# A change to a kernel

A Trainium2 kernel in Tile. Each change is traced through the code before it is run; then its result is given, and at the end why.

## The inputs

From the reference program:

~~~python
D_MODEL = 1024
BATCH = 1
SEQ = 1024
DEPTH = 1
CHUNK = 64
D_MIX = 2 * D_MODEL
SSD_WIDTH = D_MIX // 2
SSD_HEAD_DIM = 64
SSD_HEADS = SSD_WIDTH // SSD_HEAD_DIM
SSD_GROUPS = 2
SSD_HPG = SSD_HEADS // SSD_GROUPS
SSD_STATE = 128
SSD_CONV = 4
SSD_CONV_CH = SSD_WIDTH + 2 * SSD_GROUPS * SSD_STATE
SC_WIDTH = D_MIX - SSD_WIDTH
SC_GROUP_DIM = 64
SC_GROUPS = SC_WIDTH // SC_GROUP_DIM
SC_CONV = 3
IN_COLS = SSD_WIDTH + SSD_CONV_CH + SSD_HEADS + 3 * SC_WIDTH
N_EXPERT_GROUPS = 4
EXPERTS_PER_GROUP = 8
N_EXPERTS = N_EXPERT_GROUPS * EXPERTS_PER_GROUP
TOP_K_IN_GROUP = 2
D_FF_EXPERT = D_MODEL // 2
EXPERT_BLOCK = 128
EPS = 1e-6
kernel_name = "hymba_ssd_shortconv_hiermoe_layer"
_drawn_inputs = setup_inputs
def setup_inputs(seed: int = 0) -> dict:
    key = jax.random.key(seed)
    ks = jax.random.split(key, 24)
    f32 = jnp.float32
    def nrm(k, shape, scale):
        return jax.random.normal(k, shape, f32) * scale
    x = nrm(ks[0], (BATCH, SEQ, D_MODEL), 1.0)
    norm_mix = 1.0 + nrm(ks[1], (DEPTH, D_MODEL), 0.02)
    w_in = nrm(ks[2], (DEPTH, D_MODEL, IN_COLS), D_MODEL ** -0.5)
    ssd_conv_w = nrm(ks[3], (DEPTH, SSD_CONV, SSD_CONV_CH), SSD_CONV ** -0.5)
    ssd_conv_b = nrm(ks[4], (DEPTH, SSD_CONV_CH), 0.01)
    dt0 = jnp.exp(jax.random.uniform(ks[5], (DEPTH, SSD_HEADS), f32,
                                     minval=math.log(1e-3), maxval=math.log(1e-1)))
    dt_bias = dt0 + jnp.log(-jnp.expm1(-dt0))
    a_log = jnp.log(jax.random.uniform(ks[6], (DEPTH, SSD_HEADS), f32, minval=1.0, maxval=16.0))
    d_skip = 1.0 + nrm(ks[7], (DEPTH, SSD_HEADS), 0.1)
    ssd_norm = 1.0 + nrm(ks[8], (DEPTH, SSD_WIDTH), 0.02)
    sc_conv_w = nrm(ks[9], (DEPTH, SC_CONV, SC_WIDTH), SC_CONV ** -0.5)
    sc_norm = 1.0 + nrm(ks[10], (DEPTH, SC_WIDTH), 0.02)
    w_out = nrm(ks[11], (DEPTH, D_MIX, D_MODEL), D_MIX ** -0.5)
    norm_ffn = 1.0 + nrm(ks[12], (DEPTH, D_MODEL), 0.02)
    w_router_group = nrm(ks[13], (DEPTH, D_MODEL, N_EXPERT_GROUPS), D_MODEL ** -0.5)
    w_router_expert = nrm(ks[14], (DEPTH, N_EXPERT_GROUPS, D_MODEL, EXPERTS_PER_GROUP), D_MODEL ** -0.5)
    w_gate = nrm(ks[15], (DEPTH, N_EXPERTS, D_MODEL, D_FF_EXPERT), D_MODEL ** -0.5)
    w_up = nrm(ks[16], (DEPTH, N_EXPERTS, D_MODEL, D_FF_EXPERT), D_MODEL ** -0.5)
    w_down = nrm(ks[17], (DEPTH, N_EXPERTS, D_FF_EXPERT, D_MODEL), D_FF_EXPERT ** -0.5)
    final_norm = 1.0 + nrm(ks[18], (D_MODEL,), 0.02)
    return {"x": x, "norm_mix": norm_mix, "w_in": w_in, "ssd_conv_w": ssd_conv_w,
            "ssd_conv_b": ssd_conv_b, "dt_bias": dt_bias, "a_log": a_log, "d_skip": d_skip,
            "ssd_norm": ssd_norm, "sc_conv_w": sc_conv_w, "sc_norm": sc_norm, "w_out": w_out,
            "norm_ffn": norm_ffn, "w_router_group": w_router_group,
            "w_router_expert": w_router_expert, "w_gate": w_gate, "w_up": w_up,
            "w_down": w_down, "final_norm": final_norm}
def setup_inputs(seed=0):
    import zlib
    import numpy as np
    out = dict(_drawn_inputs(seed))
    spreads = {}
    factors = {'ssd_conv_b': 4.485,
     'ssd_norm': 2.924,
     'sc_norm': 2.709,
     'norm_ffn': 2.813,
     'final_norm': 2.902}
    for name, (base, spread) in spreads.items():
        noise = np.random.default_rng([zlib.crc32(name.encode()), seed]).standard_normal(out[name].shape)
        drawn = base * np.exp(spread * noise) if base else spread * noise
        out[name] = __import__('jax').numpy.asarray(drawn.astype(out[name].dtype))
    for name, factor in factors.items():
        out[name] = (out[name] * factor).astype(out[name].dtype)
    return out
~~~

## The kernel

This version passes the check below. Parts that the changes do not touch are left out, as marked.

~~~python
from contextlib import ExitStack
import concourse.bass as bass
import concourse.tile as tile
from concourse import mybir
from concourse._compat import with_exitstack
F32 = mybir.dt.float32
FR = mybir.dt.float32r
BF = mybir.dt.bfloat16
I32 = mybir.dt.int32
AF = mybir.ActivationFunctionType
OP = mybir.AluOpType
AX = mybir.AxisListType
P = 128
T = 1024
D = 1024
TB = 512
NT = 4
KD = D // P
H = 16
HP = 64
NE = 32
NG = 4
EG = 8
FF = 512
CAP = 96
NX = T * 2 // CAP
EPS = 1e-6
BIG = 1e30
FAR = 2048.0
@with_exitstack
def layer(ctx: ExitStack, tc: tile.TileContext, x, norm_mix, w_in, ssd_conv_w, ssd_conv_b, dt_bias,
          a_log, d_skip, ssd_norm, sc_conv_w, sc_norm, w_out, norm_ffn, w_router_group,
# ... lines 33 to 36 left out
    cst = ctx.enter_context(tc.tile_pool(name="cst", bufs=1))
    rg = ctx.enter_context(tc.tile_pool(name="rg", bufs=1))
    tk = ctx.enter_context(tc.tile_pool(name="tk", bufs=4))
    ps = ctx.enter_context(tc.tile_pool(name="ps", bufs=1, space=bass.MemoryType.PSUM))
    dr = ctx.enter_context(tc.tile_pool(name="dr", bufs=1, space=bass.MemoryType.DRAM))
    ctx.enter_context(tc.manual_schedule())
    def C(shape, name, dt=F32):
        return cst.tile(shape, dt, name=name)
    def region(tag, shape, dt=F32):
        return rg.tile(shape, dt, name=tag, tag=tag)
    def temp():
        return tk.tile([P, 512], F32, name="tk")
    def junk():
        return tk.tile([P, D], BF, name="junk", tag="tk")
    def acc_bank():
        return ps.tile([P, 512], F32, name="acc", bufs=4)
    def sd_bank():
        return ps.tile([P, 512], F32, name="sd", bufs=3)
    def sm_bank():
        return ps.tile([P, 512], F32, name="sm")
    def row_bcast(ap, n, parts=P):
        return bass.AP(tensor=ap.tensor, offset=ap.offset, ap=[[0, parts], [1, n]])
    def rows_of(t):
        return bass.IndirectOffsetOnAxis(ap=t, axis=0)
    act, dve, pe, pool, sp = nc.scalar, nc.vector, nc.tensor, nc.gpsimd, nc.sync
    def copy_a(o, i, scale=1.0):
        act.activation(o, i, AF.Copy, scale=scale)
    def stt(o, a, s, b, op0, op1):
        dve.scalar_tensor_tensor(o, a, s, b, op0=op0, op1=op1)
    def tt(o, a, b, op):
        dve.tensor_tensor(o, a, b, op=op)
    def inv_root(o, i, n):
        act.activation(o, i, AF.Sqrt, bias=eps[:o.shape[0]], scale=1.0 / n)
        dve.reciprocal(o, o)
    acT_d = dr.tile([2 * 64, P], F32, name="acT_d")
    rb_d = dr.tile([2 * 16, TB], F32, name="rb_d")
    hg_d = dr.tile([T, D], F32, name="hg_d")
    acc_d = dr.tile([T, D], F32, name="acc_d")
    X = {}
    def load_x(h, tag):
        t = region(tag, [P, NT, D])
        for i in range(NT):
            sp.dma_start(t[:, i], x[h * TB + i * P:h * TB + (i + 1) * P, :])
        return t
# ... lines 81 to 86 left out
    WR = region("WR", [P, 2, 2048])
    W = [region(f"W{i}", [P, 2, 1024], FR) for i in range(4)]
    blocks, loads = [], []
    def add_blocks(kind, h, js, w, c0, r0):
        for j in js:
            if kind == "dt" or j % 2 == 0:
                loads.append((w[r0:r0 + D, c0 + j * P:c0 + j * P + (P if kind == "dt" else 2 * P)], KD))
            blocks.append((kind, h, j, len(loads) - 1, 0 if kind == "dt" else j % 2))
# ... lines 95 to 107 left out
    NB = len(blocks)
    HB = NB // 2
    def load_w(s):
        if s < len(loads):
            src, k = loads[s]
            n = k * src.shape[1]
            sp.dma_start(WR[:, s % 2, 0:n].rearrange("p (k c) -> p k c", k=k), src.rearrange("(k p) c -> p k c", p=P))
    def raw_w(b):
        kind, _, _, s, c = blocks[b]
        if kind == "z":
            return WR[:, s % 2, c * 1024:(c + 1) * 1024]
        if kind == "dt":
            return WR[:, s % 2, 0:1024].rearrange("p (k c) -> p k c", k=KD)[:, :, 0:H]
        return WR[:, s % 2].rearrange("p (k c) -> p k c", k=KD)[:, :, c * P:(c + 1) * P]
    def split_w(b, copy=copy_a):
        if b < NB:
            kind = blocks[b][0]
            o = [W[b % 4][:, i] for i in range(2)]
            if kind == "dt":
                v = o[0].rearrange("p (k c) -> p k c", k=KD)
                o = [v[:, :, 0:H], v[:, :, H:2 * H]]
            elif kind != "z":
                o = [t.rearrange("p (k c) -> p k c", k=KD) for t in o]
            copy(o[0], raw_w(b))
            tt(o[1], raw_w(b), o[0].bitcast(F32), OP.subtract)
# ... lines 133 to 137 left out
    jp = tk.tile([P, P], I32, name="jp", tag="tk")
    pool.iota(jp, pattern=[[1, P]], base=0, channel_multiplier=-1)
    ident = C([P, P], "ident")
    dve.tensor_scalar(ident, jp, 0.0, None, op0=OP.is_equal)
# ... lines 142 to 162 left out
    S = C([P, D], "S")
# ... lines 164 to 169 left out
    ssx = C([P, 9], "ssx")
    rsx = C([P, 9], "rsx")
# ... lines 172 to 176 left out
    g2 = C([P, D], "g2")
    lg = C([P, NT, 36], "lg")
    pc = C([P, 116], "pc")
    def PC(i):
        return pc[:, i:i + 1]
    def prep_stats(h, i, o=None):
        act.activation(junk() if o is None else o, X[h][:, i], AF.Square, accum_out=ssx[:, h * 4 + i:h * 4 + i + 1])
    def prep_root(h, a, b):
        s = slice(h * 4 + a, h * 4 + b)
        inv_root(rsx[:, s], ssx[:, s], D)
    def prep_scale(h, i):
        dve.tensor_scalar(X[h][:, i], X[h][:, i], rsx[:, h * 4 + i:h * 4 + i + 1], None, op0=OP.mult)
    def halves(o, k, pt, scale):
        copy_a(o[:, 0, k], pt, scale=scale)
        stt(o[:, 1, k], pt, scale, o[:, 0, k].bitcast(F32), OP.mult, OP.subtract)
    def transpose_in(src, k, o, scale):
        pt = sd_bank()
        for i in range(NT):
            pe.transpose(pt[:, i * P:(i + 1) * P], src[:, i, k * P:(k + 1) * P], ident)
        halves(o, k, pt, scale)
    XT, XB, Y, SC, SCT, SST = {}, {}, {}, {}, {}, {}
    TA_IN = ("TA", "TB")
    todo, U = {}, {}
    def at(n, f, *a):
        todo.setdefault(n, []).append((f, a))
    def mm_block(o, b, t, start, stop):
        w = W[b % 4].rearrange("p s (k c) -> p s k c", k=KD)
        for k in range(KD):
            pe.matmul(o, w[:, 0, k], t[:, 0, k], start=start and k == 0, stop=False)
            pe.matmul(o, w[:, 0, k], t[:, 1, k], start=False, stop=False)
            pe.matmul(o, w[:, 1, k], t[:, 0, k], start=False, stop=stop and k == KD - 1)
    def mm_dt(o, b, t, k):
        w = W[b % 4][:, 0].rearrange("p (k c) -> p k c", k=KD)[:, k, 0:2 * H]
        for s in range(2):
            pe.matmul(o[0:2 * H, :], w, t[:, s, k], start=k == 0 and s == 0, stop=k == KD - 1 and s == 1)
    def mm_z(o, b, t, u):
        w = W[b % 4].rearrange("p s (k c) -> p s k c", k=2)
        for i in range(NT):
            c = slice(i * P, (i + 1) * P)
            for q in range(2):
                k = 2 * u + q
                pe.matmul(o[i], t[:, 0, k, c], w[:, 0, q], start=k == 0, stop=False)
                pe.matmul(o[i], t[:, 0, k, c], w[:, 1, q], start=False, stop=False)
                pe.matmul(o[i], t[:, 1, k, c], w[:, 0, q], start=False, stop=k == KD - 1)
    pt = sd_bank()
# ... lines 222 to 242 left out
    def dt_post(h, j, pt):
        U["dt"] = temp()
        dve.tensor_copy(U["dt"][0:2 * H, :], pt[0:2 * H, :])
    def dt_turn(h):
        t = U.pop("dt")
        pt = sd_bank()
        for i in range(NT):
            pe.transpose(pt[:, i * 2 * H:(i + 1) * 2 * H], t[0:2 * H, i * P:(i + 1) * P], ident[0:2 * H, 0:2 * H])
        dt_soft(h, pt)
    def b64(t):
        return t[:, None, :].to_broadcast([P, NT, H])
    def v64(t):
        return t.rearrange("p (c h) -> p c h", c=NT)
# ... lines 256 to 279 left out
    CUM = {}
    def cum_mm(h):
        pt = CUM[h] = sd_bank()
        pe.matmul(pt[:, 0:64], upper, adt, start=True, stop=True)
        pe.matmul(pt[:, 64:128], ones, adt, start=True, stop=True)
        pe.matmul(pt[0:64, 128:256], adt, upper, start=True, stop=True)
    def cum_out(h):
        pt = CUM.pop(h)
        acT = temp()[0:64, 0:P]
        dve.tensor_copy(acT, pt[0:64, 128:256])
        pool.dma_start(acT_d[h * 64:(h + 1) * 64, :], acT)
        dve.tensor_copy(ac, pt[:, 0:64])
        tt(wdt, pt[:, 64:128], ac, OP.subtract)
        act.activation(eac, pt[:, 0:64], AF.Exp)
        act.activation(dec, pt[:, 64:128], AF.Exp)
        act.activation(wdt, wdt, AF.Exp)
        tt(wdt, wdt, dtt, OP.mult)
    def xbc_post(h, i, pt):
        o = XB[h][:, i]
        def w(q):
            return PC(8 + q * 12 + i)
        act.activation(o, pt, AF.Identity, bias=PC(56 + i), scale=w(3))
# ... lines 302 to 309 left out
    LATE = []
    def xbc_silu():
        while LATE:
            o = LATE.pop()
            act.activation(o, o, AF.Silu)
    CSB = {}
    def c_post(h, j, pt):
        CSB[j] = temp()
        copy_a(CSB[j], pt)
    def v_post(h, j, pt):
        t = U["cv"][:, j % 2]
        if h == 1:
            dve.tensor_copy(t[:, 0:2], schist[:, j])
        tt(t[:, 2:], pt, CSB.pop(j), OP.mult)
        if h == 0:
            dve.tensor_copy(schist[:, j], t[:, TB:])
        copy_a(SC[h][:, j], t[:, 2:], scale=PC(92 + j))
        stt(SC[h][:, j], t[:, 1:TB + 1], PC(84 + j), SC[h][:, j], OP.mult, OP.add)
        stt(SC[h][:, j], t[:, 0:TB], PC(76 + j), SC[h][:, j], OP.mult, OP.add)
    SQ, SUM = {}, {}
    def parts(t):
        hi, lo = (tk.tile([P, 512], FR, name="part", tag="tk") for _ in range(2))
        copy_a(hi, t)
        tt(lo, t, hi.bitcast(F32), OP.subtract)
        return hi, lo
    def b_post(h, j, pt):
        tt(SC[h][:, j], SC[h][:, j], pt, OP.mult)
        act.activation(pt, SC[h][:, j], AF.Square)
        SQ[j] = parts(pt)
    def sc_sum(h, j):
        if j == 0:
            SUM[h] = sm_bank()
        for s, q in enumerate(SQ.pop(j)):
            pe.matmul(SUM[h][0:16, :], selw[:, j * 16:(j + 1) * 16], q, start=j == 0 and s == 0, stop=j == 7 and s == 1)
    RB = {}
    def sc_root(h):
        gs = temp()[0:16, :]
        inv_root(gs, SUM.pop(h)[0:16, :], 64)
        pool.dma_start(rb_d[h * 16:(h + 1) * 16, :], gs)
        RB[h] = region("P1", [P, KD, TB])
        for s in range(2):
            src = rb_d[h * 16 + s:h * 16 + s + 1, :]
            pool.dma_start(RB[h][s * 64:(s + 1) * 64],
                           bass.AP(tensor=src.tensor, offset=src.offset, ap=[[0, 64], [2 * TB, KD], [1, TB]]))
    def sc_norm_out(h, js):
        if js[0] == 0:
            SCT[h] = region(TA_IN[1 - h], [P, 2, KD, TB], FR)
        for j in js:
            o = SC[h][:, j]
            stt(o, o, PC(100 + j), RB[h][:, j], OP.mult, OP.mult)
            copy_a(SCT[h][:, 0, j], o)
        for j in js:
            tt(SCT[h][:, 1, j], SC[h][:, j], SCT[h][:, 0, j].bitcast(F32), OP.subtract)
    def ssd_seg_load(h, u):
        c, g = divmod(u, 2)
        src = acT_d[h * 64 + c * 16 + g * 8:h * 64 + c * 16 + g * 8 + 8, :]
        pool.dma_start(U["seg"][:, u % 3], row_bcast(src, 8 * P).rearrange("p (h l) -> p h l", h=8))
    def hd(t):
        return t.rearrange("p (h d) -> p h d", h=8)
    def per_head(t, c, g):
        a = t[:, c * H + g * 8:c * H + g * 8 + 8]
        return a[:, :, None].to_broadcast([P, 8, HP])
    def ssd_t(h, u):
        c, g = divmod(u, 2)
        cs = slice(c * P, (c + 1) * P)
        pt, pb = sd_bank(), sd_bank()
        for i in range(4):
            pe.transpose(pt[:, i * P:(i + 1) * P], XB[h][:, g * 4 + i, cs], ident)
        pe.transpose(pb[:, 0:P], XB[h][:, 8 + g, cs], ident)
        pe.matmul(pb[:, P:2 * P], XB[h][:, 8 + g, cs], XB[h][:, 10 + g, cs], start=True, stop=True)
        U["t", u] = pt, pb
    def ssd_decay(h, u):
        c, g = divmod(u, 2)
        seg = U["seg"][:, u % 3]
        for r in range(8):
            k = c * H + g * 8 + r
            act.activation(seg[:, r], seg[:, r], AF.Relu, bias=ac[:, k:k + 1], scale=-1.0)
        act.activation(seg, seg, AF.Exp, scale=-1.0)
    def ssd_e(h, u):
        c, g = divmod(u, 2)
        pt, pb = U.pop(("t", u))
        w = U["xw"][:, u % 2]
        seg = U["seg"][:, u % 3]
        tt(U["CB"][:, u % 2], pb[:, P:2 * P], upper, OP.mult)
        copy_a(U["Bt"][:, u % 2], pb[:, 0:P])
        tt(seg, seg, U["CB"][:, u % 2][:, None, :].to_broadcast([P, 8, P]), OP.mult)
        tt(hd(w[:, 0]), hd(pt), per_head(dtt, c, g), OP.mult)
        tt(hd(w[:, 1]), hd(pt), per_head(wdt, c, g), OP.mult)
        tt(hd(w[:, 2]), hd(pt), dsk[:, g * 8:g * 8 + 8][:, :, None].to_broadcast([P, 8, HP]), OP.mult)
# ... lines 399 to 430 left out
    def z_post(h, j, pt):
        if j % 4 == 3:
            for i in range(NT):
                zs = temp()
                act.activation(zs, pt[i], AF.Silu)
                y = Y[h][:, i, j // 4 * 512:(j // 4 + 1) * 512]
                tt(y, y, zs, OP.mult)
    def y_stats(h, g):
        sq = junk()
        for i in range(NT):
            act.activation(sq[:, :512], Y[h][:, i, g * 512:(g + 1) * 512], AF.Square,
                           accum_out=ssz[:, g * 4 + i:g * 4 + i + 1])
    def y_norm(h):
        inv_root(rsz, ssz, 512)
        for g in range(2):
            for i in range(NT):
                y = Y[h][:, i, g * 512:(g + 1) * 512]
                dve.tensor_scalar(y, y, rsz[:, g * 4 + i:g * 4 + i + 1], None, op0=OP.mult)
    def silu_ready():
        act.activation(root, eps, AF.Silu)
    def y_out(h, ks):
        if ks[0] == 0:
            SST[h] = region(TA_IN[h], [P, 2, KD, TB], FR)
        for k in ks:
            transpose_in(Y[h], k, SST[h], PC(68 + k))
    OUT, HT, LG, XR = {}, {}, {}, {}
    def o_room(h):
        U["ring"] = region("P2", [P, 8, 512])
    def ring(kind, j):
        o, n = ((0, 1), (1, 3), (4, 2), (6, 2))[kind]
        return U["ring"][:, o + j % n]
    def rows(t):
        return t.rearrange("p (i c) -> p i c", i=NT)
    def dram_cols(t, h, j):
        return t[h * TB:(h + 1) * TB, j * P:(j + 1) * P].rearrange("(i p) c -> p i c", p=P)
    def x_load(h, j):
        sp.dma_start(rows(ring(0, j)), dram_cols(x, h, j))
    def x_turn(h, j):
        pt = sd_bank()
        xr = ring(0, j)
        for i in range(NT):
            pe.transpose(pt[:, i * P:(i + 1) * P], xr[:, i * P:(i + 1) * P], ident)
        copy_a(ring(1, j), pt)
    def o_post(h, j, pt):
        tt(ring(1, j), ring(1, j), pt, OP.add)
        if not (h == 1 and j == KD - 1):
            HT[j] = parts(ring(1, j))
    def h_logits(h, j):
        if j == 0:
            LG[h] = sm_bank()
        for s, q in enumerate(HT.pop(j)):
            pe.matmul(LG[h][0:72, :], wr2[:, j], q, start=j == 0 and s == 0, stop=j == KD - 1 - h and s == 1)
    def h_diag():
        dve.tensor_scalar(S[:, 0:P], ident, PC(108 + KD - 1), None, op0=OP.mult)
    def h_turn_last():
        ht = ring(1, KD - 1)
        pt = [sd_bank(), sd_bank()]
        for o, m in zip(pt, (S[:, 0:P], ident)):
            for i in range(NT):
                c = slice(i * P, (i + 1) * P)
                if m is ident:
                    pe.transpose(o[:, c], ht[:, c], ident)
                else:
                    pe.matmul(o[:, c], ht[:, c], m, start=True, stop=True)
        for o, t, d in zip(pt, (ring(0, 0), ring(3, KD - 1)), (hg_d, acc_d)):
            copy_a(t, o)
            sp.dma_start(dram_cols(d, 1, KD - 1), rows(t))
    def h_turn(h, j):
        pt = sd_bank()
        ht = ring(1, j)
        for i in range(NT):
            pe.transpose(pt[:, i * P:(i + 1) * P], ht[:, i * P:(i + 1) * P], ident)
        c = slice(j * P, (j + 1) * P)
        tt(rows(ring(2, j)), rows(pt), g2[:, None, c].to_broadcast([P, NT, P]), OP.mult)
        copy_a(ring(3, j), pt)
        sp.dma_start(dram_cols(hg_d, h, j), rows(ring(2, j)))
        sp.dma_start(dram_cols(acc_d, h, j), rows(ring(3, j)))
    def h_stats(h, j):
        sq = junk()
        for i in range(NT):
            act.activation(sq[:, :P], ring(3, j)[:, i * P:(i + 1) * P], AF.Square,
                           accum_out=ssh[:, i, j:j + 1])
    def h_root(h):
        s = slice(h * 4, h * 4 + 4)
        dve.tensor_reduce(rsh[:, s, None], ssh, axis=AX.X, op=OP.add)
        inv_root(rsh[:, s], rsh[:, s], D)
    def h_rows(h):
        U["lgT"] = temp()[0:72, :]
        copy_a(U["lgT"], LG.pop(h)[0:72, :])
    def h_cols_last():
        pt = sd_bank()
        for i in range(NT):
            pe.matmul(pt[:, i * 36:(i + 1) * 36], ring(1, KD - 1)[:, i * P:(i + 1) * P], R["wr7"], start=True, stop=True)
        tt(lg, lg, pt[:, 0:NT * 36].rearrange("p (i e) -> p i e", i=NT), OP.add)
    def h_cols(h):
        pt = sd_bank()
        for i in range(NT):
            pe.transpose(pt[:, i * 72:(i + 1) * 72], U["lgT"][:, i * P:(i + 1) * P], ident[0:72, 0:72])
        v = pt[:, 0:NT * 72].rearrange("p (i e) -> p i e", i=NT)
        dve.tensor_copy(lg, v[:, :, 0:36])
        tt(lg, lg, v[:, :, 36:72], OP.add)
    R = {}
    def route_load():
        R["val"] = C([P, NT, 2, 2, NE], "val")
        wr = R["wr"] = R["val"].rearrange("p i k a e -> p (i k a e)")[:, 0:KD * 36].rearrange("p (k e) -> p k e", k=KD)
        for o, n, src in ((0, NG, w_router_group[0]),) + tuple(
                (NG + EG * g, EG, w_router_expert[0, g]) for g in range(NG)):
            pool.dma_start(wr[:, :, o:o + n], src.rearrange("(k p) e -> p k e", p=P))
        pool.dma_start(g2, row_bcast(norm_ffn, D))
    def route_const():
        R["onesb"] = C([P, P], "onesb", BF)
        pool.memset(R["onesb"], 1.0)
        ii = tk.tile([P, P], I32, name="ii", tag="tk")
        pool.iota(ii, pattern=[[1, P]], base=0, channel_multiplier=0)
        R["slot"] = C([P, P], "slot")
        dve.tensor_copy(R["slot"], ii)
        R["rev"] = C([P, NE], "rev")
        dve.tensor_scalar(R["rev"], R["slot"][:, :NE], -1.0, float(NE), op0=OP.mult, op1=OP.add)
        it = C([P, 8], "it", I32)
        pool.iota(it, pattern=[[P, 8]], base=1, channel_multiplier=1)
        R["tok"] = C([P, 8], "tok")
        dve.tensor_copy(R["tok"], it)
        R["E"] = C([P, 8, 2, NE], "E", BF)
        R["M"] = C([P, 8, NE], "M", BF)
        R["M0"] = C([P, NE], "M0", BF)
        R["gate"] = C([P, 8, 2], "gate")
        R["pos"] = C([P, 8, 2], "pos")
        R["tab"] = C([CAP, 3, NE], "tab")
        R["idx"] = C([CAP, NE], "idx", I32)
        R["tmp"] = C([P, NT, NE], "tmp")
        R["lem"] = C([P, NT, NE], "lem")
        R["others"] = C([P, NT, NG], "others")
        R["tokv"] = C([P, NT, 2, NE], "tokv", FR)
        R["off"] = C([P, 8], "off")
        dve.tensor_scalar(R["off"], R["tok"], -1.0 - FAR, None, op0=OP.add)
        R["sm"] = C([P, NT, 8], "smalls")
        wr = R["wr"]
# ... lines 568 to 571 left out
    def route_weights():
        wr = R["wr"]
        copy_a(wr2[:, :, 0:36], wr)
        tt(wr2[:, :, 36:72], wr, wr2[:, :, 0:36].bitcast(F32), OP.subtract)
    def one(i):
        return R["sm"][:, :, i:i + 1]
    def first(o, v, n, m, op=OP.is_equal):
        dve.tensor_reduce(m, v, axis=AX.X, op=OP.max)
        t = R["tmp"][:, :, :n]
        tt(t, v, m.to_broadcast([P, NT, n]), OP.is_ge)
        tt(t, t, R["rev"][:, None, :n].to_broadcast([P, NT, n]), OP.mult)
        dve.tensor_reduce(one(7), t, axis=AX.X, op=OP.max)
        tt(o, t, one(7).to_broadcast([P, NT, n]), op)
    def route_choose(h):
        lem = R["lem"]
        others = R["others"]
        first(others, lg[:, :, 0:NG], NG, one(0), OP.is_lt)
        g8 = [P, NT, NG, EG]
        stt(lem.rearrange("p i (g e) -> p i g e", g=NG), others[:, :, :, None].to_broadcast(g8), -BIG,
            lg[:, :, NG:].rearrange("p i (g e) -> p i g e", g=NG), OP.mult, OP.add)
        E = R["E"][:, h * 4:h * 4 + 4]
        first(E[:, :, 0], lem, NE, one(2))
        stt(lem, E[:, :, 0], -1e8 * BIG, lem, OP.mult, OP.add)
        first(E[:, :, 1], lem, NE, one(3))
        tt(R["M"][:, h * 4:h * 4 + 4], E[:, :, 0], E[:, :, 1], OP.add)
    def route_gates(h):
        E = R["E"][:, h * 4:h * 4 + 4]
# ... lines 599 to 604 left out
        act.activation(ex, ex, AF.Exp)
        act.activation(one(4), one(4), AF.Exp)
        dve.tensor_reduce(one(1), ex, axis=AX.X, op=OP.add)
        dve.tensor_scalar(one(5), one(4), 1.0, None, op0=OP.add)
# ... lines 609 to 612 left out
        for k in range(2):
            v = R["val"][:, :, k]
            tt(v[:, :, 0], E[:, :, k], g[:, :, k:k + 1].to_broadcast([P, NT, NE]), OP.mult)
            tt(v[:, :, 1], E[:, :, k], r.to_broadcast([P, NT, NE]), OP.mult)
    def route_pos_mm(h):
        M = R["M"]
        pt = R["pp"] = sd_bank()
        for i in range(NT):
            o = pt[:, i * NE:(i + 1) * NE]
# ... lines 622 to 630 left out
    def route_pos(h):
        E = R["E"][:, h * 4:h * 4 + 4]
        off = R["off"][:, h * 4:h * 4 + 4]
        for k in range(2):
            tt(R["tokv"][:, :, k], E[:, :, k], off[:, :, None].to_broadcast([P, NT, NE]), OP.mult)
        pt = R.pop("pp")[:, 0:NT * NE].rearrange("p (i e) -> p i e", i=NT)
        R["oh"] = []
        for k in range(2):
            pos = R["pos"][:, h * 4:h * 4 + 4, k:k + 1]
            tt(R["tmp"], E[:, :, k], pt, OP.mult)
            dve.tensor_reduce(pos, R["tmp"], axis=AX.X, op=OP.add)
            o = tk.tile([P, 512], FR, name="oh", tag="tk").rearrange("p (i s) -> p i s", i=NT)[:, :, :CAP]
            R["oh"].append(o)
            tt(o, R["slot"][:, None, :CAP].to_broadcast([P, NT, CAP]), pos.to_broadcast([P, NT, CAP]), OP.is_equal)
    def route_tab(h, part):
        pt = R["tp"] = sd_bank()
        n = 0
        for k in range(2):
            for i in range(NT):
                if part:
                    pe.matmul(pt[:CAP, 0:2 * NE], R["oh"][k][:, i].bitcast(F32),
                              R["val"][:, i, k].rearrange("p a e -> p (a e)"), start=n == 0, stop=n == 7)
                else:
                    pe.matmul(pt[:CAP, 0:NE], R["oh"][k][:, i], R["tokv"][:, i, k], start=n == 0, stop=n == 7)
                n += 1
    def route_tab_out(h, part):
        pt = R.pop("tp")[:CAP, 0:(1 + part) * NE].rearrange("p (a e) -> p a e", a=1 + part)
        tab = R["tab"][:, 1:3] if part else R["tab"][:, 0:1]
        if h == 0:
            dve.tensor_copy(tab, pt)
        else:
            tt(tab, tab, pt, OP.add)
    def route_index(a, b):
        stt(R["idx"][:, a:b], R["tp"][:CAP, a:b], FAR, R["tab"][:, 0, a:b], OP.add, OP.add)
    order = [("g", 0), ("u", 0)]
    for e in range(NE):
        if e + 1 < NE - 1:
            order += [("g", e + 1), ("u", e + 1)]
        order += [("d", e)]
        if e == NE - 2:
            order += [("g", e + 1), ("u", e + 1)]
    HALVES = [("SC", 0), ("SC", 1), ("P1", 0), ("P1", 1), ("N", 0), ("Y", 0), ("Y", 1), ("TA", 0), ("TA", 1), ("TA", 2),
              ("TA", 3), ("WR", 0), ("WR", 1), ("P2", 0), ("P2", 1)]
    NR = len(HALVES)
    raw = {}
    place = {q: q for q in range(NR)}
    LEAD, FALL, Q1, LEAD1, TAGS = 8, 16, 150, 4, ("TA", "WR", "P2", "P1")
    def reuse(q):
        n = len(place)
        lead = max(LEAD, NR - q // FALL) if q < Q1 else LEAD1
        if HALVES[place[q]][0] == "N" or n - q > lead and HALVES[place[q]][0] in TAGS:
            return
        place[n] = place[q]
        load_m(n)
    def raw_half(q):
        tag, i = HALVES[place[q]]
        if tag not in raw:
            raw[tag] = region(tag, [P, {"TA": 8192, "N": 2048}.get(tag, 4096)])
        return raw[tag][:, i * 2048:(i + 1) * 2048]
    def load_m(q):
        if q < 2 * len(order):
            kind, e = order[q // 2]
            src = {"g": w_gate, "u": w_up, "d": w_down}[kind]
            sp.dma_start(raw_half(q), src[e, q % 2])
    def split_hi(c):
        copy_a(W[(NB + c) % 4][:, 0], raw_half(c // 2)[:, c % 2 * 1024:(c % 2 + 1) * 1024])
    def split_lo(c):
        tt(W[(NB + c) % 4][:, 1], raw_half(c // 2)[:, c % 2 * 1024:(c % 2 + 1) * 1024], W[(NB + c) % 4][:, 0].bitcast(F32), OP.subtract)
    def split_m(c):
        if c < 4 * len(order):
            split_hi(c)
            split_lo(c)
            if c % 2:
                reuse(c // 2)
# ... lines 705 to 759 left out
    for n in range(NB):
        kind, h, j = blocks[n][:3]
# ... lines 762 to 779 left out
        if kind in ("s", "d"):
# ... lines 781 to 789 left out
        elif kind == "dt":
            pt = acc_bank()
            for k in range(KD):
                mm_dt(pt, n, XT[h], k)
        else:
            pt = acc_bank()
            mm_block(pt, n, XT[h], True, True)
        if n + 3 < NB and blocks[n + 3][4] == 0:
# ... lines 798 to 805 left out
        if n == NB - 1:
            o_post(h, j, pt)
        for f, a in todo.pop(n, []):
            f(*a)
        last = kind, h, j, pt
# ... lines 811 to 818 left out
                if n + 2 == NB:
                    at(n + 1, h_cols, h)
            if n + 2 < NB:
                at(n + 2, h_stats, h, j)
    h_cols_last()
    EB = region("TB", [P, 8192], FR)
    GX = EB[:CAP, 4608:6656].bitcast(F32).rearrange("p (s c) -> p s c", s=2)
    pool.memset(GX, 0.0)
    h_turn_last()
    h_stats(1, KD - 2)
    h_stats(1, KD - 1)
    load_m(13)
    load_m(14)
# ... lines 832 to 837 left out
    def more_count():
        pt = sd_bank()
        for i in range(8):
            pe.matmul(pt[:, 0:NE], R["onesb"], R["M"][:, i], start=i == 0, stop=i == 7)
        return pt
    def more_blocks(pt):
        nb, sa, sb = R["tmp"][:, 0], R["tmp"][:, 1], R["tmp"][:, 2]
        dve.tensor_scalar(nb, pt[:, 0:NE], float(CAP), None, op0=OP.is_gt)
        for i in range(2, (T - 1) // CAP + 1):
            stt(nb, pt[:, 0:NE], float(CAP * i), nb, OP.is_gt, OP.add)
        src, dst = nb, sa
        for d in (1, 2, 4, 8, 16):
            dve.tensor_copy(dst[:, :d], src[:, :d])
            tt(dst[:, d:], src[:, d:], src[:, :NE - d], OP.add)
            src, dst = dst, (sb if dst is sa else sa)
        R["nb"], R["cum"] = nb, src
    def more_list():
        R["nx"] = C([1, 1], "nx", I32)
        dve.tensor_copy(R["nx"], R["cum"][0:1, NE - 1:NE])
        R["xe"], R["xr"] = C([P, NX], "xe"), C([P, NX], "xr")
        for a, b in ((0, 16), (16, NX)):
            n = b - a
            t = R["val"].rearrange("p i k a e -> p (i k a) e")[:, :n]
            tt(t, R["cum"][:, None, :].to_broadcast([P, n, NE]), R["slot"][:, a:b][:, :, None].to_broadcast([P, n, NE]),
               OP.is_le)
            dve.tensor_reduce(R["xe"][:, a:b, None], t, axis=AX.X, op=OP.add)
            tt(t, t, R["nb"][:, None, :].to_broadcast([P, n, NE]), OP.mult)
            dve.tensor_reduce(R["xr"][:, a:b, None], t, axis=AX.X, op=OP.add)
        tt(R["xr"], R["slot"][:, 0:NX], R["xr"], OP.subtract)
        dve.tensor_scalar(R["xr"], R["xr"], 1.0, float(CAP), op0=OP.add, op1=OP.mult)
        dve.tensor_scalar(R["xe"], R["xe"], float(NE - 1), None, op0=OP.min)
    def more_block(b):
        f = region("P1", [P, 4096])
        e_f, r_f = f[:, 0:1], f[:, 1:2]
        dve.tensor_scalar(f[:, 2:3], R["slot"][:, bass.ds(b, 1)], FAR, None, op0=OP.mult)
        lx = tk.tile([P, 512], I32, name="tk", tag="tk")[:CAP, 0:1]
        dve.tensor_copy(f[:CAP, 3:4], R["idx"][:, LAST])
        tt(lx, f[:CAP, 3:4], f[:CAP, 2:3], OP.add)
        pool.indirect_dma_start(out=acc_d, out_offset=rows_of(lx), in_=zr(), in_offset=None,
                                bounds_check=T - 1, oob_is_err=False)
        dve.tensor_copy(e_f, R["xe"][:, bass.ds(b, 1)])
        dve.tensor_copy(r_f, R["xr"][:, bass.ds(b, 1)])
        e_i = tk.tile([P, 512], I32, name="tk", tag="tk")
        dve.tensor_copy(e_i[0:1, 0:1], e_f[0:1])
        ev = sp.value_load(e_i[0:1, 0:1], min_val=0, max_val=NE - 1)
        w = {}
        for kind, src, tag in (("g", w_gate, "SC"), ("u", w_up, "P2"), ("d", w_down, "Y")):
            w[kind] = region(tag, [P, 4096])
            sp.dma_start(w[kind].rearrange("p (s c) -> p s c", s=2), src[bass.ds(ev, 1)].rearrange("e s p c -> p (e s) c"))
        sel, oh = f[:, 32:64], f[:, 128:128 + CAP]
        dve.tensor_scalar(sel, R["slot"][:, 0:NE], e_f, None, op0=OP.is_equal)
        pt = sd_bank()
        n = 0
        for i in range(8):
            for k in range(2):
# ... lines 893 to 899 left out
                q = f[:, 69:70]
                tt(q, R["pos"][:, i, k:k + 1], r_f, OP.subtract)
                dve.tensor_scalar(oh, R["slot"][:, :CAP], q, None, op0=OP.is_equal)
                pe.matmul(pt[:CAP, 0:3], oh, v, start=n == 0, stop=n == 15)
                n += 1
        tab, far = f[:CAP, 70:73], f[:CAP, 73:74]
        dve.tensor_copy(tab, pt[:CAP, 0:3])
        dve.tensor_scalar(far, tab[:, 0:1], 0.0, FAR, op0=OP.is_equal, op1=OP.mult)
        idx = tk.tile([P, 512], I32, name="tk", tag="tk")[:CAP, 0:1]
        stt(idx, tab[:, 0:1], -1.0, far, OP.add, OP.add)
        z = region("W0", [P, 2, D])
        pool.memset(z[:CAP, 0], 0.0)
        pool.indirect_dma_start(out=z[:CAP, 0], out_offset=None, in_=hg_d,
                                in_offset=rows_of(idx),
                                bounds_check=T - 1, oob_is_err=False)
        xt = region("W1", [P, KD, CAP])
        for s in range(2):
            pt = sd_bank()
            for k in range(4):
                q = s * 4 + k
                pe.transpose(pt[:, k * CAP:(k + 1) * CAP], z[:CAP, 0, q * P:(q + 1) * P], ident[:CAP, :CAP])
            copy_a(xt[:, s * 4:s * 4 + 4], pt[:, 0:4 * CAP].rearrange("p (k t) -> p k t", k=4))
        pg, pu = acc_bank(), acc_bank()
        for pt, kind in ((pg, "g"), (pu, "u")):
            for k in range(KD):
                pe.matmul(pt[:CAP], xt[:, k], w[kind][:, k * 512:(k + 1) * 512], start=k == 0, stop=k == KD - 1)
        sg, hid = f[:CAP, 512:1024], f[:CAP, 1024:1536]
        act.activation(sg, pg[:CAP], AF.Silu, scale=tab[:, 2:3])
        stt(hid, pu[:CAP], tab[:, 2:3], sg, OP.mult, OP.mult)
        pt = sd_bank()
        for k in range(4):
            pe.transpose(pt[:, k * CAP:(k + 1) * CAP], hid[:, k * P:(k + 1) * P], ident[:CAP, :CAP])
        ht = f[:, 1536:1536 + 4 * CAP].rearrange("p (k t) -> p k t", k=4)
        copy_a(ht, pt[:, 0:4 * CAP].rearrange("p (k t) -> p k t", k=4))
        for n in range(2):
            pt = acc_bank()
            for k in range(4):
                c = k * 1024 + n * 512
                pe.matmul(pt[:CAP], ht[:, k], w["d"][:, c:c + 512], start=k == 0, stop=k == 3)
            act.activation(z[:CAP, 1, n * 512:(n + 1) * 512], pt[:CAP], AF.Copy, scale=tab[:, 1:2])
        pool.indirect_dma_start(out=acc_d, out_offset=rows_of(idx),
                                in_=z[:CAP, 1], in_offset=None, bounds_check=T - 1, oob_is_err=False,
                                compute_op=OP.add)
        pool.memset(z[:CAP, 0], 0.0)
        pool.indirect_dma_start(out=z[:CAP, 0], out_offset=None, in_=acc_d, in_offset=rows_of(idx),
                                bounds_check=T - 1, oob_is_err=False)
        norm_rows(z[:CAP, 1], z[:CAP, 0], fg()[:CAP], 0)
        pool.indirect_dma_start(out=out, out_offset=rows_of(idx), in_=z[:CAP, 1], in_offset=None,
                                bounds_check=T - 1, oob_is_err=False)
    XTE = [EB[:, i * 1536:(i + 1) * 1536].rearrange("p (s k t) -> p s k t", s=2, k=KD) for i in range(2)]
    HTE = EB[:, 3072:4608].rearrange("p (s e k t) -> p s e k t", s=2, e=2, k=4)
    more = region("N", [CAP, 2, D])
    YE = [S[:CAP], g2[:CAP], more[:, 0], more[:, 1]]
    def gather(e):
        if e < NE:
            pool.indirect_dma_start(
                out=GX[:, e % 2], out_offset=None, in_=hg_d,
                in_offset=rows_of(R["idx"][:, e:e + 1]),
                bounds_check=T - 1, oob_is_err=False)
    def turned(o, pt):
        v = pt[:, 0:4 * CAP].rearrange("p (k t) -> p k t", k=4)
        copy_a(o[:, 0], v)
        tt(o[:, 1], v, o[:, 0].bitcast(F32), OP.subtract)
    def tok_trans(e):
        if e < NE:
            g = GX[:, e % 2].rearrange("t (k q) -> t k q", k=KD)
            for s in range(2):
                pt = acc_bank()
                for k in range(4):
                    pe.transpose(pt[:, k * CAP:(k + 1) * CAP], g[:, s * 4 + k], ident[:CAP, :CAP])
                turned(XTE[e % 2][:, :, s * 4:s * 4 + 4], pt)
    PS, SG, HID = {}, {}, {}
    def mm_gu(c, kind, e):
        r = c % 4
        if r == 0:
            PS[kind, e] = acc_bank()[:CAP]
        pt = PS[kind, e]
        w = W[(NB + c) % 4].rearrange("p s (k f) -> p s k f", k=2)
        a = XTE[e % 2]
        for q in range(2):
            k = 2 * r + q
            pe.matmul(pt, a[:, 0, k], w[:, 0, q], start=k == 0, stop=False)
            pe.matmul(pt, a[:, 0, k], w[:, 1, q], start=False, stop=False)
            pe.matmul(pt, a[:, 1, k], w[:, 0, q], start=False, stop=k == KD - 1)
    def mm_d(c, e):
        k = c % 4
        if k == 0:
            PS["d", e] = [sd_bank()[:CAP], sd_bank()[:CAP]]
        w = W[(NB + c) % 4].rearrange("p s (n f) -> p s n f", n=2)
        a = HTE[:, e % 2]
        for n, pt in enumerate(PS["d", e]):
            pe.matmul(pt, a[:, 0, k], w[:, 0, n], start=k == 0, stop=False)
            pe.matmul(pt, a[:, 0, k], w[:, 1, n], start=False, stop=False)
            pe.matmul(pt, a[:, 1, k], w[:, 0, n], start=False, stop=k == 3)
    def silu_gate(e):
        SG[e] = temp()[:CAP]
        act.activation(SG[e], PS.pop(("g", e)), AF.Silu, scale=R["tab"][:, 2, e:e + 1])
    def hidden(e):
        HID[e] = temp()[:CAP]
        stt(HID[e], PS.pop(("u", e)), R["tab"][:, 2, e:e + 1], SG.pop(e), OP.mult, OP.mult)
    def hid_trans(e):
        hid = HID.pop(e)
        pt = sm_bank()
        for k in range(4):
            pe.transpose(pt[:, k * CAP:(k + 1) * CAP], hid[:, k * P:(k + 1) * P], ident[:CAP, :CAP])
        turned(HTE[:, e % 2], pt)
    def down_out(e):
        y = YE[e % len(YE)]
        for n, pt in enumerate(PS.pop(("d", e))):
            act.activation(y[:, n * 512:(n + 1) * 512], pt, AF.Copy, scale=R["tab"][:, 1, e:e + 1])
        pool.indirect_dma_start(
            out=acc_d, out_offset=rows_of(R["idx"][:, e:e + 1]),
            in_=y, in_offset=None, bounds_check=T - 1, oob_is_err=False, compute_op=OP.add)
    gather(0)
    h_root(1)
    route_gates(1)
    tok_trans(0)
    route_index(1, NE)
    R.pop("tp")
    split_lo(3)
    reuse(1)
# ... lines 1021 to 1023 left out
    for e in range(NE):
# ... lines 1025 to 1029 left out
            between.setdefault(3 if e == 1 else u - 6, []).append((tok_trans, e))
            between.setdefault(3 if e == 1 else u - 6, []).append((gather, e + 2))
        if e < NE - 1:
            between.setdefault(d + (9 if e < NE - 3 else 4), []).append((down_out, e))
    fin = lambda i: raw["TA"][:, i * D:(i + 1) * D]
    fg = lambda: raw["WR"][:, 0:D]
    zr = lambda: raw["WR"][:CAP, D:2 * D]
    zo = lambda: raw["WR"][:CAP, 2 * D:3 * D]
    LAST = slice(NE - 1, NE)
    def fin_load():
        sp.dma_start(fg(), row_bcast(final_norm, D))
        pool.memset(zr(), 0.0)
        for i in range(8):
            sp.dma_start(fin(i), acc_d[i * P:(i + 1) * P, :])
        pool.indirect_dma_start(out=zr(), out_offset=None, in_=acc_d, in_offset=rows_of(R["idx"][:, LAST]),
                                bounds_check=T - 1, oob_is_err=False)
    def fin_norm(a, b):
        for i in range(a, b):
            act.activation(junk(), fin(i), AF.Square, accum_out=ssx[:, i:i + 1])
            inv_root(rsx[:, i:i + 1], ssx[:, i:i + 1], D)
            stt(fin(i), fin(i), rsx[:, i:i + 1], fg(), OP.mult, OP.mult)
            sp.dma_start(out[i * P:(i + 1) * P, :], fin(i))
    def norm_rows(o, i, g, n):
        act.activation(junk()[:CAP], i, AF.Square, accum_out=ssx[:CAP, n:n + 1])
        inv_root(rsx[:CAP, n:n + 1], ssx[:CAP, n:n + 1], D)
        stt(o, i, rsx[:CAP, n:n + 1], g, OP.mult, OP.mult)
    def fin_last():
        for n, pt in enumerate(PS.pop(("d", NE - 1))):
            c = slice(n * 512, (n + 1) * 512)
            stt(zr()[:, c], pt, R["tab"][:, 1, LAST], zr()[:, c], OP.mult, OP.add)
        norm_rows(zo(), zr(), fg()[:CAP], 8)
    def fin_last_out():
        pool.indirect_dma_start(out=out, out_offset=rows_of(R["idx"][:, LAST]), in_=zo(), in_offset=None,
                                bounds_check=T - 1, oob_is_err=False)
    end = 4 * len(order)
    for c in range(end):
        kind, e = order[c // 4]
# ... lines 1067 to 1070 left out
        if c == 1:
            route_tab(1, 1)
            route_tab_out(1, 1)
        for f, x in between.pop(c + 1, []):
            f(x)
        split_m(c + 4)
# ... lines 1077 to 1084 left out
        elif c == end - 5:
            act.activation(root, eps, AF.Sqrt)
        elif c == end - 1:
            fin_norm(0, 5)
# ... lines 1089 to 1094 left out
_INS = ["x", "norm_mix", "w_in", "ssd_conv_w", "ssd_conv_b", "dt_bias", "a_log", "d_skip", "ssd_norm",
        "sc_conv_w", "sc_norm", "w_out", "norm_ffn", "w_router_group", "w_router_expert", "w_gate",
        "w_up", "w_down", "final_norm"]
_OUTS = [((1, T, D), "float32")]
def kernel(**inputs):
# ... lines 1100 to 1104 left out
    for name in _INS:
# ... lines 1106 to 1111 left out
        args.append(nc.dram_tensor(f"in_{name}_dram", a.shape, mybir.dt.from_np(a.dtype), kind="ExternalInput").ap())
    for i, (shape, dtype) in enumerate(_OUTS):
        dt = mybir.dt.from_np(np.dtype(dtype))
        args.append(nc.dram_tensor(f"out_{i}_dram", shape, dt, kind="ExternalOutput").ap())
# ... lines 1116 to 1120 left out
~~~

## The check

Each version is built for the chip and then run in the instruction-level simulator with its race detector on. The run must end, and the outputs must be finite and agree with the reference within bounds. A version can fail by a data race, a semaphore race, a deadlock, NaN or inf, wrong values, a read of memory that it has not written, or a refusal by the build. The simulator fills memory that was never written with NaN and refuses most reads of bytes that still belong to an earlier tile. Tile gives a tile its slot at its first write; tiles of one tag take their slots in the order in which the code first writes them, while other ready work may be reordered; a deadlock over slots is found when the kernel is built.

## Change 1, to the kernel above

~~~diff
--- before.py
+++ after.py
@@ -23,6 +23,7 @@
 EG = 8
 FF = 512
 CAP = 96
+CW = 112
 NX = T * 2 // CAP
 EPS = 1e-6
 BIG = 1e30
@@ -555,8 +556,14 @@
         R["M0"] = C([P, NE], "M0", BF)
         R["gate"] = C([P, 8, 2], "gate")
         R["pos"] = C([P, 8, 2], "pos")
-        R["tab"] = C([CAP, 3, NE], "tab")
-        R["idx"] = C([CAP, NE], "idx", I32)
+        R["tab"] = C([CW, 3, NE], "tab")
+        R["idx"] = C([P, NE], "idx", I32)
+        pool.memset(R["idx"], int(FAR))
+        ip = tk.tile([P, 2, 64], I32, name="ip", tag="tk")
+        pool.iota(ip, pattern=[[1, 2], [2, 64]], base=0, channel_multiplier=0)
+        R["place"] = C([P, CW], "place", BF)
+        dve.tensor_copy(R["place"], ip.rearrange("p a b -> p (a b)")[:, 0:CW])
+        pool.memset(R["place"][:, CAP // 2:64], -1.0)
         R["tmp"] = C([P, NT, NE], "tmp")
         R["lem"] = C([P, NT, NE], "lem")
         R["others"] = C([P, NT, NG], "others")
@@ -639,29 +646,29 @@
             pos = R["pos"][:, h * 4:h * 4 + 4, k:k + 1]
             tt(R["tmp"], E[:, :, k], pt, OP.mult)
             dve.tensor_reduce(pos, R["tmp"], axis=AX.X, op=OP.add)
-            o = tk.tile([P, 512], FR, name="oh", tag="tk").rearrange("p (i s) -> p i s", i=NT)[:, :, :CAP]
+            o = tk.tile([P, 512], FR, name="oh", tag="tk").rearrange("p (i s) -> p i s", i=NT)[:, :, :CW]
             R["oh"].append(o)
-            tt(o, R["slot"][:, None, :CAP].to_broadcast([P, NT, CAP]), pos.to_broadcast([P, NT, CAP]), OP.is_equal)
+            tt(o, R["place"][:, None, :].to_broadcast([P, NT, CW]), pos.to_broadcast([P, NT, CW]), OP.is_equal)
     def route_tab(h, part):
         pt = R["tp"] = sd_bank()
         n = 0
         for k in range(2):
             for i in range(NT):
                 if part:
-                    pe.matmul(pt[:CAP, 0:2 * NE], R["oh"][k][:, i].bitcast(F32),
+                    pe.matmul(pt[:CW, 0:2 * NE], R["oh"][k][:, i].bitcast(F32),
                               R["val"][:, i, k].rearrange("p a e -> p (a e)"), start=n == 0, stop=n == 7)
                 else:
-                    pe.matmul(pt[:CAP, 0:NE], R["oh"][k][:, i], R["tokv"][:, i, k], start=n == 0, stop=n == 7)
+                    pe.matmul(pt[:CW, 0:NE], R["oh"][k][:, i], R["tokv"][:, i, k], start=n == 0, stop=n == 7)
                 n += 1
     def route_tab_out(h, part):
-        pt = R.pop("tp")[:CAP, 0:(1 + part) * NE].rearrange("p (a e) -> p a e", a=1 + part)
+        pt = R.pop("tp")[:CW, 0:(1 + part) * NE].rearrange("p (a e) -> p a e", a=1 + part)
         tab = R["tab"][:, 1:3] if part else R["tab"][:, 0:1]
         if h == 0:
             dve.tensor_copy(tab, pt)
         else:
             tt(tab, tab, pt, OP.add)
     def route_index(a, b):
-        stt(R["idx"][:, a:b], R["tp"][:CAP, a:b], FAR, R["tab"][:, 0, a:b], OP.add, OP.add)
+        stt(R["idx"][:CW, a:b], R["tp"][:CW, a:b], FAR, R["tab"][:, 0, a:b], OP.add, OP.add)
     order = [("g", 0), ("u", 0)]
     for e in range(NE):
         if e + 1 < NE - 1:
@@ -822,7 +829,7 @@
                 at(n + 2, h_stats, h, j)
     h_cols_last()
     EB = region("TB", [P, 8192], FR)
-    GX = EB[:CAP, 4608:6656].bitcast(F32).rearrange("p (s c) -> p s c", s=2)
+    GX = EB[:, 5376:7424].bitcast(F32).rearrange("p (s c) -> p s c", s=2)
     pool.memset(GX, 0.0)
     h_turn_last()
     h_stats(1, KD - 2)
@@ -870,9 +877,9 @@
         f = region("P1", [P, 4096])
         e_f, r_f = f[:, 0:1], f[:, 1:2]
         dve.tensor_scalar(f[:, 2:3], R["slot"][:, bass.ds(b, 1)], FAR, None, op0=OP.mult)
-        lx = tk.tile([P, 512], I32, name="tk", tag="tk")[:CAP, 0:1]
-        dve.tensor_copy(f[:CAP, 3:4], R["idx"][:, LAST])
-        tt(lx, f[:CAP, 3:4], f[:CAP, 2:3], OP.add)
+        lx = tk.tile([P, 512], I32, name="tk", tag="tk")[:, 0:1]
+        dve.tensor_copy(f[:, 3:4], R["idx"][:, LAST])
+        tt(lx, f[:, 3:4], f[:, 2:3], OP.add)
         pool.indirect_dma_start(out=acc_d, out_offset=rows_of(lx), in_=zr(), in_offset=None,
                                 bounds_check=T - 1, oob_is_err=False)
         dve.tensor_copy(e_f, R["xe"][:, bass.ds(b, 1)])
@@ -946,10 +953,11 @@
         norm_rows(z[:CAP, 1], z[:CAP, 0], fg()[:CAP], 0)
         pool.indirect_dma_start(out=out, out_offset=rows_of(idx), in_=z[:CAP, 1], in_offset=None,
                                 bounds_check=T - 1, oob_is_err=False)
-    XTE = [EB[:, i * 1536:(i + 1) * 1536].rearrange("p (s k t) -> p s k t", s=2, k=KD) for i in range(2)]
-    HTE = EB[:, 3072:4608].rearrange("p (s e k t) -> p s e k t", s=2, e=2, k=4)
-    more = region("N", [CAP, 2, D])
-    YE = [S[:CAP], g2[:CAP], more[:, 0], more[:, 1]]
+    XTE = [EB[:, i * 1792:(i + 1) * 1792].rearrange("p (s k t) -> p s k t", s=2, k=KD) for i in range(2)]
+    HTE = EB[:, 3584:5376].rearrange("p (s e k t) -> p s e k t", s=2, e=2, k=4)
+    more = region("N", [P, 2, D])
+    pool.memset(more[96:P], 0.0)
+    YE = [S, g2, more[:, 0], more[:, 1]]
     def gather(e):
         if e < NE:
             pool.indirect_dma_start(
@@ -957,22 +965,22 @@
                 in_offset=rows_of(R["idx"][:, e:e + 1]),
                 bounds_check=T - 1, oob_is_err=False)
     def turned(o, pt):
-        v = pt[:, 0:4 * CAP].rearrange("p (k t) -> p k t", k=4)
+        v = pt[:, 0:4 * CW].rearrange("p (k t) -> p k t", k=4)
         copy_a(o[:, 0], v)
         tt(o[:, 1], v, o[:, 0].bitcast(F32), OP.subtract)
     def tok_trans(e):
         if e < NE:
-            g = GX[:, e % 2].rearrange("t (k q) -> t k q", k=KD)
+            g = GX[:CW, e % 2].rearrange("t (k q) -> t k q", k=KD)
             for s in range(2):
                 pt = acc_bank()
                 for k in range(4):
-                    pe.transpose(pt[:, k * CAP:(k + 1) * CAP], g[:, s * 4 + k], ident[:CAP, :CAP])
+                    pe.transpose(pt[:, k * CW:(k + 1) * CW], g[:, s * 4 + k], ident[:CW, :CW])
                 turned(XTE[e % 2][:, :, s * 4:s * 4 + 4], pt)
     PS, SG, HID = {}, {}, {}
     def mm_gu(c, kind, e):
         r = c % 4
         if r == 0:
-            PS[kind, e] = acc_bank()[:CAP]
+            PS[kind, e] = acc_bank()[:CW]
         pt = PS[kind, e]
         w = W[(NB + c) % 4].rearrange("p s (k f) -> p s k f", k=2)
         a = XTE[e % 2]
@@ -984,7 +992,7 @@
     def mm_d(c, e):
         k = c % 4
         if k == 0:
-            PS["d", e] = [sd_bank()[:CAP], sd_bank()[:CAP]]
+            PS["d", e] = [sd_bank()[:CW], sd_bank()[:CW]]
         w = W[(NB + c) % 4].rearrange("p s (n f) -> p s n f", n=2)
         a = HTE[:, e % 2]
         for n, pt in enumerate(PS["d", e]):
@@ -992,21 +1000,21 @@
             pe.matmul(pt, a[:, 0, k], w[:, 1, n], start=False, stop=False)
             pe.matmul(pt, a[:, 1, k], w[:, 0, n], start=False, stop=k == 3)
     def silu_gate(e):
-        SG[e] = temp()[:CAP]
+        SG[e] = temp()[:CW]
         act.activation(SG[e], PS.pop(("g", e)), AF.Silu, scale=R["tab"][:, 2, e:e + 1])
     def hidden(e):
-        HID[e] = temp()[:CAP]
+        HID[e] = temp()[:CW]
         stt(HID[e], PS.pop(("u", e)), R["tab"][:, 2, e:e + 1], SG.pop(e), OP.mult, OP.mult)
     def hid_trans(e):
         hid = HID.pop(e)
         pt = sm_bank()
         for k in range(4):
-            pe.transpose(pt[:, k * CAP:(k + 1) * CAP], hid[:, k * P:(k + 1) * P], ident[:CAP, :CAP])
+            pe.transpose(pt[:, k * CW:(k + 1) * CW], hid[:, k * P:(k + 1) * P], ident[:CW, :CW])
         turned(HTE[:, e % 2], pt)
     def down_out(e):
         y = YE[e % len(YE)]
         for n, pt in enumerate(PS.pop(("d", e))):
-            act.activation(y[:, n * 512:(n + 1) * 512], pt, AF.Copy, scale=R["tab"][:, 1, e:e + 1])
+            act.activation(y[:CW, n * 512:(n + 1) * 512], pt, AF.Copy, scale=R["tab"][:, 1, e:e + 1])
         pool.indirect_dma_start(
             out=acc_d, out_offset=rows_of(R["idx"][:, e:e + 1]),
             in_=y, in_offset=None, bounds_check=T - 1, oob_is_err=False, compute_op=OP.add)
@@ -1033,8 +1041,8 @@
             between.setdefault(d + (9 if e < NE - 3 else 4), []).append((down_out, e))
     fin = lambda i: raw["TA"][:, i * D:(i + 1) * D]
     fg = lambda: raw["WR"][:, 0:D]
-    zr = lambda: raw["WR"][:CAP, D:2 * D]
-    zo = lambda: raw["WR"][:CAP, 2 * D:3 * D]
+    zr = lambda: raw["WR"][:, D:2 * D]
+    zo = lambda: raw["WR"][:, 2 * D:3 * D]
     LAST = slice(NE - 1, NE)
     def fin_load():
         sp.dma_start(fg(), row_bcast(final_norm, D))
@@ -1050,14 +1058,15 @@
             stt(fin(i), fin(i), rsx[:, i:i + 1], fg(), OP.mult, OP.mult)
             sp.dma_start(out[i * P:(i + 1) * P, :], fin(i))
     def norm_rows(o, i, g, n):
-        act.activation(junk()[:CAP], i, AF.Square, accum_out=ssx[:CAP, n:n + 1])
-        inv_root(rsx[:CAP, n:n + 1], ssx[:CAP, n:n + 1], D)
-        stt(o, i, rsx[:CAP, n:n + 1], g, OP.mult, OP.mult)
+        m = o.shape[0]
+        act.activation(junk()[:m], i, AF.Square, accum_out=ssx[:m, n:n + 1])
+        inv_root(rsx[:m, n:n + 1], ssx[:m, n:n + 1], D)
+        stt(o, i, rsx[:m, n:n + 1], g, OP.mult, OP.mult)
     def fin_last():
         for n, pt in enumerate(PS.pop(("d", NE - 1))):
             c = slice(n * 512, (n + 1) * 512)
-            stt(zr()[:, c], pt, R["tab"][:, 1, LAST], zr()[:, c], OP.mult, OP.add)
-        norm_rows(zo(), zr(), fg()[:CAP], 8)
+            stt(zr()[:CW, c], pt, R["tab"][:, 1, LAST], zr()[:CW, c], OP.mult, OP.add)
+        norm_rows(zo(), zr(), fg(), 8)
     def fin_last_out():
         pool.indirect_dma_start(out=out, out_offset=rows_of(R["idx"][:, LAST]), in_=zo(), in_offset=None,
                                 bounds_check=T - 1, oob_is_err=False)
~~~

### Trace

1. Hunks in order.
 - `CW = 112`: a new constant.
 - `route_const`: `tab` gets 112 rows and `idx` 128 rows, filled with 2048. A temporary `ip` (tag `tk`) feeds a new BF16 tile `place`.
 - `route_pos`, `route_tab`, `route_tab_out`, `route_index`: one-hot and table width 112.
 - `GX` moves to columns 5376:7424 on 128 rows of `TB`.
 - `more_block`: `lx` and `f[:, 3:4]` on 128 rows.
 - `XTE`, `HTE`: 112-wide. `more` becomes `[P, 2, D]` on tag `N`, with `pool.memset(more[96:P], 0.0)`. `YE` uses whole tiles.
 - `turned`, `tok_trans`, `mm_gu`, `mm_d`, `silu_gate`, `hidden`, `hid_trans`, `down_out`: 112 rows or columns.
 - `zr`, `zo`, `norm_rows`, `fin_last`: 128 rows, with the scaled add on 112.

2. Is `place` a correct map? The iota gives a + 2b at flat position 64a + b. Positions 0..47 hold 0, 2, ..., 94. Positions 48..63 would hold 96..126 and are overwritten with -1 by `pool.memset(R["place"][:, CAP // 2:64], -1.0)`. Positions 64..111 hold 1, 3, ..., 95. That is 96 distinct slots, all exact in BF16. `pos` is a sum of E times a matmul count; part of `route_pos_mm` is left out. Counts are not negative, so -1 matches nothing if `pt` holds counts as its use suggests.

3. What index do padding rows get? Rows 48..63 of `R["oh"]` are zero, so both halves contribute 0 and `route_index` writes 0 + 2048 + 0. Rows 112..127 keep the memset's 2048. All exceed `bounds_check=T - 1` with `oob_is_err=False`, so they are skipped. A real token contributes token - 2048, giving the token number. `tab` rows 48..63 are zero gates. Nothing is wrong here.

4. Does `ip` strain tag `tk`? It is 512 bytes per partition against 2048-byte slots. `ii` is read once, by `dve.tensor_copy(R["slot"], ii)`, before `ip` is written, so the slot that `ii` held can serve. The `ip` copy into `place` follows directly. `place` adds 224 bytes per partition and the other shapes grow only in partitions. The space total cannot be formed from the printed lines, and growth is small.

5. Do the EB views overlap? XTE: 2 × 8 × 112 = 1792 each, ending at 3584. HTE: 2 × 2 × 4 × 112 = 1792, ending at 5376. GX: 2048, ending at 7424, below 8192. `pool.memset(GX, 0.0)` covers all 128 rows, so the skipped gather rows read zeros. The views are disjoint.

6. Are PSUM widths legal? Four transposes take 448 fp32 columns, within a 512-column bank. The transpose identity is `ident[:CW, :CW]`, matching 112 input rows. Accumulators are `[112, 512]`, one bank. These operands fit.

7. Who writes rows 112..127 of the `YE` sources, now read by the scatter? `g2` is loaded by a 128-row broadcast. `S` is a `[P, D]` tile whose full writes lie in left-out lines; `h_diag` covers only its first 128 columns. For `more`, the memset covers rows 96..127, and `act.activation(y[:CW, ...])` later overwrites 96..111. The values look covered, but the time of that memset needs its own trace.

8. When can `more` take its slot? `more = region("N", [P, 2, D])` is a tile of tag `N` in a pool with `bufs=1`. The weights also use that tag: `HALVES[4]` is `("N", 0)`, and `raw_half(4)` makes `raw["N"]`. Tile gives the slot at the first write. Before the change, the first write of `more` was in `down_out(2)`, deep in the expert loop. Now it is the pool memset, ahead of `gather(0)` and of the loop.

9. When is `raw["N"]` last read? `place[4] = 4`, and `reuse` returns for `"N"`, so only half q = 4 lives there: `order[2]`, which is `("g", 1)`, first half. `split_hi(c)` and `split_lo(c)` use `raw_half(c // 2)`, so c = 8 and c = 9 read it. `split_m(c + 4)` runs in the main loop, so these occur at loop trips c = 4 and c = 5, after the memset in code order. The `load_m(4)` call is on a left-out line. It cannot come from `reuse`, which starts at n = 15; `load_m(13)` and `load_m(14)` follow earlier prologue loads, so half 4 was presumably loaded before them. `raw["N"]` thus holds the slot when the memset is reached.

10. Can splits 8 and 9 finish without the pool? Split 8 writes `W[(NB + 8) % 4]`, the same buffer as c = 0 and c = 4. It must follow the PE reads of `mm_gu` for c = 4, which is `("u", 0)`. That reads `XTE[0]`, written by `tok_trans(0)`, which transposes `GX[:CW, 0]`, filled by `gather(0)`. `gather(0)` is a `pool.indirect_dma_start` issued after the memset on the same engine.

11. The ring closes: the memset waits for the release of `raw["N"]`; that waits for splits 8 and 9; split 8 waits for `mm_gu` at c = 4; that waits for `tok_trans(0)` and `gather(0)`; `gather(0)` stands behind the memset on the pool queue. The Trainium skill states that GpSimdE's queue is strict FIFO, so nothing passes a blocked memset at run time.

12. Could the order be changed in the build? Other ready work may be reordered in general, and moving `gather(0)` ahead would break the ring. The kernel enters `tc.manual_schedule()` and places its work by hand, which points to code order being kept on each engine. If `load_m(4)` instead came after the memset, `more` would hold the sole slot until its last scatter, while c = 8 needs `raw["N"]` long before; that also has no way forward.

13. Remaining places. `zr` is zeroed on 128 rows and `fin_last` adds on 112, so `norm_rows(zo(), zr(), fg(), 8)` reads written rows, with `fg()` broadcast to 128. The call from `more_block` passes a CAP-row output, so `m` is 96 and its behaviour is unchanged. `lx` on 128 rows adds FAR × b to 2048 in padding rows, still out of bounds. These close.

14. Weighing: the slot map, indices and widths hold together. The fault met first is the early first write of `more` on single-slot tag `N`, whose holder can be freed only by work that depends on a gather queued behind that write. The forecast is a slot deadlock found when the kernel is built; the doubt left is whether the builder may move the gather ahead.

Verdict before the run: it deadlocks (chance of passing: 17 in 100).

### Result

The version deadlocked.

~~~text
DeadlockException: Deadlock detected!
Tile N_5728 (needed by I-5729, InstMemset from kernel.py::959) is waiting for a slot of tag 'N' (without tag= or offset=, a tile's tag is its name) of pool 'rg' (bufs=1); all of that tag's slots are held by N_5277.
If the tiles on a line above must be live at the same time, raise bufs= for their tag or give some of them another tag.
  line 1125, in kernel: with tile.TileContext(nc) as tc:
~~~

## Trying a fix

Steps 8 to 11 found this fault: N_5728 is `more`, I-5729 its memset at kernel.py::959, and N_5277 evidently `raw["N"]` holding the one slot (bufs=1). The repair can first write `more` after splits 8 and 9; `down_out(2)`, its first user, is late enough.

~~~diff
--- before.py
+++ after.py
@@ -957,5 +957,4 @@
     HTE = EB[:, 3584:5376].rearrange("p (s e k t) -> p s e k t", s=2, e=2, k=4)
     more = region("N", [P, 2, D])
-    pool.memset(more[96:P], 0.0)
     YE = [S, g2, more[:, 0], more[:, 1]]
     def gather(e):
@@ -1013,4 +1012,6 @@
         turned(HTE[:, e % 2], pt)
     def down_out(e):
+        if e == 2:
+            pool.memset(more[96:P], 0.0)
         y = YE[e % len(YE)]
         for n, pt in enumerate(PS.pop(("d", e))):
~~~

By `down_out(2)`, splits 8 and 9 stand well behind in code order, so tag `N` can be released without a later gather. The one memset still zeroes both halves' rows 112 to 127 before either scatter reads them, and the copies to rows 96 to 111 follow it. No space is added. The remaining risk is a hidden fault in the 128-row gathers or scatters, or in a left-out line still sized by `CAP`. Chance of passing: 85 in 100.

The patched version passed the check.

The run confirms the cure: the build got past the slot wait and the check passed in full, though the patched version was not run on a chip. Only the place of the memset changed, so no part of the change is lost. Given up is the early clear: the copies of `down_out(2)`, which overlap it in rows 96 to 111, now wait for a memset that stands directly before them. That `raw["N"]` was the holder, and where `between` puts `down_out(2)`, rests partly on left-out lines.

## Why change 1 failed

The rule that decides the case comes from the statement of the check: Tile gives a tile its slot at its first write, not at the `region` call. In the original kernel the first write of `more` was the copy in `down_out(2)`, whose down chunks begin at c = 40, long after the splits of trips 4 and 5. That distance protected the single slot.

On a chip. The build stops while the instructions are being ordered, so no program exists and nothing reaches a chip.

The trace in hindsight. The trace's forecast was right, and by the true cause: steps 8 to 11 traced the early first write, its holder and the ring through `gather(0)`.

Step 5 is false in "so the skipped gather rows read zeros": `GX` is zeroed once and its two halves are reused by `e % 2`, so from expert 2 on, slots below 96 that stay empty can hold rows of an earlier expert of the same parity. Their gates are zero and their indices are out of bounds, so the result is unharmed. Rows 48 to 63 and 112 to 127 are the ones sure to stay zero throughout.

Step 3 is false in "Rows 48..63 of `R["oh"]` are zero": the rows of that tile are tokens, and its columns 48 to 63 are the zero ones. The matmul of `route_tab` turns these columns into rows 48 to 63 of the table, so the conclusion of the step stands.

Step 9's "presumably loaded before them" and step 12's code order were inferences resting on left-out lines or the builder; the message settles that an earlier N tile held the slot and that no reordering escaped the ring. Step 7 left the full writes of `S` to left-out lines; the patched version's pass bears out that the scatter may read its rows.

To carry over. When a change makes the first write of a tile come earlier, check which tiles hold the slots of its tag at that point, and whether at least one of them can finish its last use without that write and without any work that must come after it, by engine order or by data.
